# A change to a kernel

A Trainium2 kernel in Tile. Each change is traced through the code before it is run; then its result is given, and at the end why.

## The inputs

From the reference program:

~~~python
D_MODEL = 1024
BATCH = 1
SEQ = 1024
DEPTH = 2
GRID_W = 64
CTX_LEN = 256
N_MIXERS = 3
EPS = 1e-6
F32 = jnp.float32
M_EXPAND = 2
M_DI = M_EXPAND * D_MODEL
M_HEADDIM = 64
M_NH = M_DI // M_HEADDIM
M_NG = 8
M_HPG = M_NH // M_NG
M_NS = 128
M_CONV_W = 5
M_CHUNK = 128
M_CONV_CH = M_DI + 2 * M_NG * M_NS
M_IN = M_DI + M_CONV_CH + 2 * M_NH
A_HEADDIM = 64
A_NH = D_MODEL // A_HEADDIM
A_NKV = 4
A_REP = A_NH // A_NKV
A_W = A_NH * A_HEADDIM
A_KW = A_NKV * A_HEADDIM
A_IN = 2 * A_W + 2 * A_KW
A_QBLOCK = 128
ROPE_BASE = 10000.0
S_DI = D_MODEL
S_GROUP = 16
S_NG = S_DI // S_GROUP
S_P = 64
N_A = (DEPTH + N_MIXERS - 1) // N_MIXERS
N_B = (DEPTH + N_MIXERS - 2) // N_MIXERS
N_C = DEPTH // N_MIXERS
kernel_name = 'hybrid_ssd_gqa_s5_diffusion_trunk'
~~~

The reference program's inputs, by name, type and shape:

~~~text
x: float32 [1, 1024, 1024]
c: float32 [1, 1024]
ctx: float32 [1, 256, 1024]
c_ctx: float32 [1024]
norm_w: float32 [2, 1024]
mod_w: float32 [2, 1024, 3072]
mod_b: float32 [2, 3072]
final_norm_w: float32 [1024]
m_in_w: float32 [1, 1024, 6208]
m_conv_w: float32 [1, 5, 4096]
m_conv_b: float32 [1, 4096]
m_a_log: float32 [1, 2, 32]
m_dt_bias: float32 [1, 2, 32]
m_d: float32 [1, 32]
m_norm_w: float32 [1, 2048]
m_out_w: float32 [1, 2048, 1024]
a_in_w: float32 [1, 1024, 2560]
a_q_norm: float32 [1, 64]
a_k_norm: float32 [1, 64]
a_out_w: float32 [1, 1024, 1024]
s_in_w: float32 [0, 1024, 2048]
s_lambda_re: float32 [0, 2, 64, 64]
s_lambda_im: float32 [0, 2, 64, 64]
s_log_step: float32 [0, 2, 64]
s_b_re: float32 [0, 2, 64, 64, 16]
s_b_im: float32 [0, 2, 64, 64, 16]
s_c_re: float32 [0, 2, 64, 16, 64]
s_c_im: float32 [0, 2, 64, 16, 64]
s_d: float32 [0, 1024]
s_glu_w: float32 [0, 1024, 1024]
s_glu_b: float32 [0, 1024]
s_out_w: float32 [0, 1024, 1024]
~~~

## The kernel

This version passes the check below. Parts that the changes do not touch are left out, as marked.

~~~python
import heapq
from contextlib import ExitStack
from types import SimpleNamespace
import concourse.bass as bass
import concourse.tile as tile
from concourse import mybir
FT = mybir.dt.float32
FR = mybir.dt.float32r
I32 = mybir.dt.int32
AF = mybir.ActivationFunctionType
OP = mybir.AluOpType
AX = mybir.AxisListType
PSUM = bass.MemoryType.PSUM
DRAM = bass.MemoryType.DRAM
D = 1024
NT = 10
TOK = 128 * NT
KT = D // 128
EPS = 1e-6
NEVER = -1e30
NG = 8
UW = TOK + 6
CW = TOK + 2
BLOCKS = ((0, 2), (2, 6), (6, 10))
NBLK = ((0, 256), (256, 768), (768, 1280))
SUM_POOL = (0, 1, 2, 3, 5, 6, 8)
WE = 4
SC_ACT, LO_POOL = (1, 4, 7), (0, 3, 6)
ORDER = [("c", 0, q) for q in range(4)] + [("z", 0, 0)]
for g_ in range(1, 8):
    ORDER += [("c", g_, 0), ("c", g_, 1), ("z", 0, 0)] + [("z", 0, 0)] * (g_ in (2, 4, 6)) + [("c", g_, 2), ("c", g_, 3)]
ORDER += [("z", 0, 0)] * 5
NCH, NLAB = 6, 3
URGENT, LATE, DT_RANK = 30., 40., 15.
SWITCH = {"ACT": (8., 1.28), "PE": (15., .2)}
# ... lines 36 to 44 stand in the diff
        self.free, self.ops, self.turns, self.given = dict(rings), [], {}, {}
    def hold(self, ring):
        self.turns[ring] = self.turns.get(ring, 0) + 1
        return SimpleNamespace(ring=ring, users=0, n=self.turns[ring])
    def count(self, ring):
        return self.turns[ring] - 1
    def turn(self, name):
        self.turns[name] = self.turns.get(name, 0) + 1
        return self.turns[name] % 2
    def op(self, eng, f, after=(), rank=0., us=.38, takes=(), uses=(), table=None, move=MOVE, small=False):
        takes = [(h, sum(x.ring == h.ring for x in takes[:i])) for i, h in enumerate(takes)]
        holds = list({id(h): h for h in (*(h for h, _ in takes), *uses)}.values())
        o = SimpleNamespace(eng=eng, f=f, after=[a for a in after if a], rank=rank, us=us, takes=takes, holds=holds,
                            table=table, end=None, n=len(self.ops), move=.05 if small else move)
        for h in holds:
            h.users += 1
        self.ops.append(o)
        return o
    def order(self):
        todo = {}
        for o in self.ops:
            todo.setdefault(o.eng, []).append(o)
        for q in todo.values():
            q.sort(key=lambda o: (o.rank, o.n))
        busy, table, moved, now, started, events = {e: 0. for e in todo}, {}, 0., 0., [], [0.]
        ends = []
        while any(todo.values()):
# ... lines 72 to 77 left out
            for e, q in todo.items():
                if busy[e] > now + 1e-9:
                    continue
                best = None
                for o in q:
                    if best and o.rank > best[0]:
                        break
                    if any(a.end is None or a.end + (0. if a.eng == e else LINK) > now + 1e-9 for a in o.after):
                        continue
                    if any(self.free[h.ring] <= i or h.ring not in ANY and h.n != self.given.get(h.ring, 0) + i + 1
                           for h, i in o.takes):
                        continue
                    r = o.rank + (SWITCH[e][0] if o.table and o.table != table.get(e) else 0.)
                    if best is None or r < best[0]:
                        best = (r, o)
                if not best:
                    continue
                o = best[1]
                q.remove(o)
                for h, _ in o.takes:
# ... lines 98 to 100 left out
                if o.table and o.table != table.get(e):
                    table[e], us = o.table, us + SWITCH[e][1]
                busy[e] = now + us
                o.end = busy[e]
                if e == "SP":
                    moved = max(moved, o.end) + o.move
                    o.end = moved + LAND
                started.append(o)
# ... lines 109 to 114 left out
def rows(ap, parts):
# ... lines 116 to 118 left out
def emit(tc, A, out):
    nc = tc.nc
    V, S, G, T, Q = nc.vector, nc.scalar, nc.gpsimd, nc.tensor, nc.sync
# ... lines 122 to 124 left out
    BIG = right.enter_context(tc.tile_pool(name="big", bufs=1, side="right"))
# ... lines 126 to 135 left out
    def mm3(o, lh, ll, rh, rl, first, last):
        T.matmul(o, lh, rh, start=first, stop=False)
        T.matmul(o, lh, rl, start=False, stop=False)
        T.matmul(o, ll, rh, start=False, stop=last)
    class Ring:
# ... lines 141 to 144 left out
        def split(self, w):
            hi = self.pool.tile([128, 512], FR, tag="whi", bufs=self.parts, name="whi")
            lo = self.pool.tile([128, 512], FR, tag="wlo", bufs=self.parts, name="wlo")
            S.activation(hi, w, AF.Copy)
# ... lines 149 to 163 left out
    normw = P0.tile([128, 2, KT], FT, name="normw")
    cc = P0.tile([128, KT, 2], FT, name="cc")
# ... lines 166 to 168 left out
    gcol = [P0.tile([128, KT, 2], FT, name=f"gcol{i}") for i in range(2)]
    shcol = [P0.tile([128, KT, 2], FT, name=f"shcol{i}") for i in range(2)]
# ... lines 171 to 179 left out
    def mod_cols(i, shift, scale):
        V.tensor_copy(shcol[i], shift)
        V.scalar_tensor_tensor(gcol[i], scale, 1.0, normw[:, i, :, None].to_broadcast([128, KT, 2]),
                               op0=OP.add, op1=OP.mult)
    def both_parts():
        return [BIG.tile([128, KT, TOK], FR, tag=n, name=n) for n in ("inh", "inl")]
# ... lines 186 to 189 left out
    def psum(tag, shape):
        return PS.tile(shape, FT, tag=tag, bufs=PSN[tag], name=tag)
# ... lines 192 to 206 left out
    plan = Plan({"piece": 20, "xt": 4, "raw": 4, "wraw": 2, "mraw": 2, "wparts": 4, "pj": 2, "ub": 2, "ch": NCH, "zs": 2, "tc": 2,
                 "st": 1, "yd": 1, "yo": 1, "xst": 1, "Bt": 1, "PV": 1, "xw": 3, "tm": 1, "lab": NLAB, "W0": 2, "W1": 2, "es": 3})
    pool, begun = {}, []
    def change(name, **kw):
        def swap():
# ... lines 212 to 214 left out
            begun.append(st)
            pool["now"] = st.enter_context(tc.tile_pool(name=name, bufs=1, **kw))
        return swap
    first = [plan.op("-", change("su"), us=0.)]
    X = {}
    def small(rank, dst, src):
        return plan.op("SP", lambda: Q.dma_start(dst, src), [], rank, small=True)
    def sums():
        hold = [plan.hold(n) for n in ("st", "yo", "yd")]
        t, last = {}, None
        bias = P0.tile([128, 2, 16], FT, name="modbc")
        b = small(-990, bias, A["mod_bc"])
        for i in range(32):
            ch, kt = divmod(i, KT)
            hp = plan.hold("piece")
            def bring(i=i, ch=ch, kt=kt):
                if i == 0:
                    X["spare"] = BIG.tile([128, KT * TOK], FT, tag="inh", name="spare")
                w = X["spare"][:, (i % 20) * 512:(i % 20 + 1) * 512]
                Q.dma_start(w, A["mod_w"][0, kt * 128:(kt + 1) * 128, ch * 512:(ch + 1) * 512])
            def product(i=i, ch=ch, kt=kt):
                if i == 0:
                    t["p"] = [psum(n, [128, 4, 2]) for n in ("st", "yo", "yd", "yd")]
                w = X["spare"][:, (i % 20) * 512:(i % 20 + 1) * 512]
                for c in range(4):
                    T.matmul(t["p"][c][:, ch], w[:, c * 128:(c + 1) * 128], cc[:, kt], start=(kt == 0), stop=(kt == KT - 1))
            a = plan.op("SP", bring, first, -900 + i, takes=[hp])
            last = plan.op("PE", product, [a, last], -900 + i, .9, takes=hold if i == 0 else [], uses=hold + [hp])
        def columns():
# ... lines 244 to 248 left out
            mod_cols(0, m[:, 0:KT], m[:, KT:])
            X["inh"], X["inl"] = both_parts()
        return plan.op("DVE", columns, [last, b], -900, 2.2, uses=hold)
    def normalised(t, rank):
        hold, x = plan.hold("ch" if t < NCH else "xt"), {}
# ... lines 254 to 261 left out
        def mean():
            x["r"] = pool["now"].tile([128, 1], FT, tag="rs", bufs=4, name="rsq")
            V.tensor_scalar(x["r"], x["s"], 1.0 / D, EPS, op0=OP.mult, op1=OP.add)
        a = plan.op("SP", bring, first, rank, takes=[hold], move=1.75)
# ... lines 266 to 268 left out
        a = plan.op("DVE", lambda: V.tensor_scalar(x["t"], x["t"], x["r"], None, op0=OP.mult), [a], rank, 1.0, uses=[hold])
        return x, hold, a
    def modulated(b, xs, cols, rank):
        lo, hi = NBLK[b]
        n, j = hi - lo, int(lo == 0)
        for kt in range(KT):
            bank, raw, t = plan.hold("tc"), plan.hold("raw"), {}
            def turn(kt=kt, t=t):
                t["p"] = psum("tc", [128, 512])
# ... lines 278 to 285 left out
            def high(kt=kt, t=t):
                S.activation(X["inh"][:, kt, lo:hi], t["x"], AF.Copy)
            def low(kt=kt, t=t):
                (G if kt in LO_POOL else V).tensor_tensor(X["inl"][:, kt, lo:hi], t["x"], X["inh"][:, kt, lo:hi].bitcast(FT),
                                                          op=OP.subtract)
            w = n > 256
            a = plan.op("PE", turn, [x[2] for x in xs], rank, .11 * len(xs), takes=[bank], uses=[bank] + [x[1] for x in xs])
# ... lines 293 to 303 left out
    rest = [small(-850 + i, *p) for i, p in enumerate(
        [(convw, A["conv_w"]), (convb, A["conv_b"]), (dtbias, A["dt_bias"]), (a_bc, rows(A["a_log"], 128)), (mnw, A["m_norm_w"])] +
# ... lines 306 to 317 left out
    def step_sizes():
        raw, parts = plan.hold("wraw"), [plan.hold("wparts") for _ in range(2)]
# ... lines 320 to 325 left out
        def high(i):
            t[i] = BIG.tile([128, 4, 2, 64], FR, tag="whi", bufs=4, name="wd")
            S.activation(t[i][:, :, 0], halves(i), AF.Copy)
        def low(i):
            V.tensor_tensor(t[i][:, :, 1], halves(i), t[i][:, :, 0].bitcast(FT), op=OP.subtract)
        a = plan.op("SP", bring, [], DT_RANK - 40, takes=[raw])
        ws = []
        for i in range(2):
            b = plan.op("ACT", lambda i=i: high(i), [a], DT_RANK, .41, takes=[parts[i]], uses=[raw])
            ws.append(plan.op("DVE", lambda i=i: low(i), [b], DT_RANK, .42, uses=[raw, parts[i]]))
        done = []
        for b, (lo, hi) in enumerate(NBLK):
            bank, p, last = plan.hold("pj"), {}, None
            w5 = hi - lo > 256
            for kt in range(KT):
                def product(kt=kt, p=p, lo=lo, hi=hi):
                    if not kt:
                        p["p"] = psum("pj", [128, 512])[:, :hi - lo]
                    w, o = t[kt // 4][:, kt % 4], p["p"]
                    if kt:
                        T.matmul(o[0:64], w[:, 0], X["inl"][:, kt, lo:hi], start=False, stop=False)
                    T.matmul(o, w.rearrange("p a b -> p (a b)"), X["inh"][:, kt, lo:hi], start=(kt == 0), stop=(kt == KT - 1))
                    if not kt:
                        T.matmul(o[0:64], w[:, 0], X["inl"][:, kt, lo:hi], start=False, stop=False)
                last = plan.op("PE", product, [last, ws[kt // 4], ready_in[b, kt]], DT_RANK, .47 if w5 else .43,
# ... lines 351 to 357 left out
            a = step("ACT", bias, [last, rest[2]], .68 if w5 else .47, uses=[bank])
            done.append(step("DVE", both, [a], .68 if w5 else .41, uses=[bank]))
        return done
    def decays(a):
        cs = []
        for c0, c1 in ((0, 8), (8, 10)):
            bank, t = plan.hold("tc"), {}
            def turn(c0=c0, c1=c1, t=t):
                t["p"] = psum("tc", [128, 8, 2, 32])
# ... lines 367 to 372 left out
            b = step("PE", turn, a, .08 * (c1 - c0), takes=[bank])
            cs.append(step("DVE", keep, [b], .7 if c1 - c0 > 4 else .3, uses=[bank]))
        aa = step("ACT", lambda: S.activation(a_bc, a_bc, AF.Exp), [rest[3]], .26, table="exp")
# ... lines 376 to 380 left out
        e = [step("ACT", lambda: S.activation(Y["ex"], Y["ex"], AF.Exp), e, .74, table="exp")]
# ... lines 382 to 386 left out
        for k in range(7, 0, -1):
            fs.append((lambda k=k: V.scalar_tensor_tensor(Y["pp"], Y["pp"], 1.0 / (2 * k + 1), Y["zz"], op0=OP.add, op1=OP.mult), .82))
# ... lines 389 to 393 left out
        for d in range(2):
# ... lines 395 to 400 left out
            dAs.append(step("DVE", rate, dt + [aa] + dAs, .48))
# ... lines 402 to 406 left out
        ln = step("ACT", lambda: S.activation(Y["lnd"], Y["lnd"], AF.Ln), ln, .74, table="ln")
        las = []
        for d, name in ((0, "triu"), (1, "tril")):
            bank, t = plan.hold("tc"), {}
            def cum(d=d, name=name, t=t):
                t["p"] = psum("tc", [128, NT, 32])
# ... lines 413 to 417 left out
            b = step("PE", cum, [dAs[d], tr], .55, takes=[bank])
# ... lines 419 to 436 left out
        a = step("DVE", lambda: V.tensor_tensor(te_t, te_t, Y["lnd"], op=OP.add), te + [ln], .82)
        te = step("ACT", lambda: S.activation(te_t, te_t, AF.Exp), [a], .76, table="exp")
        u = step("DVE", lambda: V.tensor_tensor(u_t, Y["lnd"], Y["la"], op=OP.subtract), las + [ln], .82)
        lac = step("DVE", lambda: V.tensor_copy(tab("lac", [128, NT, 2, 32]).rearrange("p c d h -> p d c h"), Y["la"]), las, .5)
        ls, es = [], []
        for c0, c1 in ((0, 4), (4, 8), (8, 10)):
            bank, t = plan.hold("tc"), {}
            def turn(c0=c0, c1=c1, t=t):
# ... lines 445 to 463 left out
    def load(src, after=(), rank=0., raws="wraw"):
# ... lines 465 to 470 left out
            t["hi"] = BIG.tile([128, 512], FR, tag="whi", bufs=4, name="whi")
            t["lo"] = BIG.tile([128, 512], FR, tag="wlo", bufs=4, name="wlo")
            S.activation(t["hi"], t["w"], AF.Copy)
        def low():
            (G if odd else V).tensor_tensor(t["lo"], t["w"], t["hi"].bitcast(FT), op=OP.subtract)
# ... lines 476 to 480 left out
    def project(ct, rank):
        w = [load(A["w_in"][ct, :, h * 512:(h + 1) * 512], rank=rank + .1 * h) for h in range(2)]
        for b, (lo, hi) in enumerate(NBLK):
            bank, t, last = plan.hold("pj"), {}, None
            def product(kt, t=t, lo=lo, hi=hi):
                if kt == 0:
                    t["p"] = psum("pj", [128, 512])[:, :hi - lo]
                k = slice((kt % 4) * 128, (kt % 4 + 1) * 128)
                ws = w[kt // 4][0]
                mm3(t["p"], ws["hi"][:, k], ws["lo"][:, k], X["inh"][:, kt, lo:hi], X["inl"][:, kt, lo:hi], kt == 0,
                    kt == KT - 1)
            for kt in range(KT):
                last = plan.op("PE", lambda kt=kt, f=product: f(kt), [last, w[kt // 4][2], ready_in[b, kt]], rank + .01 * b,
# ... lines 494 to 498 left out
        for lo, hi, pt, bank, mm in project(16 + ct, rank):
# ... lines 500 to 515 left out
    def z_tile(zt, rank):
        for lo, hi, pt, bank, mm in project(zt, rank):
            hold, t = plan.hold("zs"), {}
            def gate(lo=lo, hi=hi, pt=pt, t=t):
# ... lines 520 to 523 left out
    def mix(g, chs, rank):
# ... lines 525 to 528 left out
        def op(eng, f, after, us, **kw):
            seq[0] += .01
            return plan.op(eng, f, after, rank + seq[0], us, **kw)
# ... lines 532 to 535 left out
        def trans(n, c):
            t0, bank, t = tok0(c), plan.hold("tc"), {}
            def turn():
# ... lines 539 to 555 left out
        def state(i):
            bank, t, mms = plan.hold("st"), {}, []
            for d, c in ((0, i), (1, BORD[i])):
# ... lines 559 to 562 left out
                def product(d=d, c=c):
                    if d == 0:
                        t["st"] = psum("st", [128, 2, 4, 64])
                    T.matmul(flat(t["st"][:, d]), s["Bt"][:, c, :], flat(t[d]), start=True, stop=True)
# ... lines 567 to 580 left out
                pv[0] = op("DVE", lambda: V.tensor_tensor(s["PV"][:, i], t["tm"], t["st"], op=OP.add), [a] + mms, .68,
                           uses=[ht, hPV, bank])
# ... lines 583 to 608 left out
            a = op("DVE", lambda: V.tensor_tensor(t["w", 0], t["w", 0], t["w", 1], op=OP.add), [w[1] for w in ws], .75,
                   uses=[w[0] for w in ws])
            a = op("DVE", lambda: V.tensor_tensor(t["w", 0], t["w", 0], t["cb"][:, None, :].to_broadcast([128, 4, 128]),
                                                  op=OP.mult), [a, b], .68, uses=[ws[0][0], bank])
# ... lines 613 to 639 left out
        def y_out(bi, q):
# ... lines 641 to 644 left out
            for d in range(2):
# ... lines 646 to 655 left out
                def outer(d=d, cs=cs):
                    t["y"] = psum("yo", [128, 512])
# ... lines 658 to 662 left out
                e = op("SP", bring, third + [e_op], .8, takes=[he])
                a = op("PE", outer, [pv[0], ac], .23 * len(cs), takes=[hy], uses=[hPV, hc])
                a = op("DVE", weigh, [a, e], .68 if n > 256 else .28, uses=[he, hy])
                last = g == NG - 1 and bi == 2
                eng, E, us = ("DVE", V, .75) if last else ("POOL", G, 1.5)
# ... lines 668 to 675 left out
                if bi == 0 or d == 1:
                    def store(d=d, lo=lo, hi=hi):
                        (S if last else Q).dma_start(y_d[2 * g + q, :, k0 + lo:k0 + hi], t["e", d][:, lo:hi])
                    op("SP", store, [a], .38, uses=[he])
# ... lines 680 to 698 left out
    def mod_later(n, q, rank):
        i, ch = LATER[n]
        both = range(1 + (n < 6))
        for kt in (2 * q, 2 * q + 1):
# ... lines 703 to 711 left out
            a = plan.op("SP", bring, third, rank - 20, takes=[raw])
# ... lines 713 to 720 left out
        b = plan.op("SP", bias, third, rank, takes=[hr], small=True)
        last = []
        for j in both:
# ... lines 724 to 727 left out
            def high(j=j, w=w):
                w["hi"] = BIG.tile([128, 512], FR, tag="whi", bufs=4, name="whi")
                w["lo"] = BIG.tile([128, 512], FR, tag="wlo", bufs=4, name="wlo")
                S.activation(w["hi"], macc[j], AF.Copy)
            def low(j=j, w=w):
                V.tensor_tensor(w["lo"], macc[j], w["hi"].bitcast(FT), op=OP.subtract)
            def total(w=w):
                w["p"] = psum("tc", [128, 512])
                T.matmul(w["p"], onesr, w["hi"], start=True, stop=False)
                T.matmul(w["p"], onesr, w["lo"], start=False, stop=True)
            def keep(k=k, w=w):
                S.activation(t["r"][k:k + 1], w["p"][k:k + 1], AF.Copy)
# ... lines 740 to 744 left out
            last.append(a)
            a = plan.op("PE", total, [a], rank, .47, takes=[bank], uses=[hp])
            a = plan.op("ACT", keep, [a], rank, .59, uses=[bank, hr])
            plan.op("SP", store, [a], rank, uses=[hr])
        done[0] = last[-1]
    chs, rank, zts = {}, 0., iter(range(16))
    for kind, g, q in ORDER:
        rank += 10
        if kind == "z":
            z_tile(next(zts), rank)
            continue
        chs.setdefault(g, []).append(conv_tile((2 * g, 2 * g + 1, 16 + g, 24 + g)[q], rank))
# ... lines 757 to 767 left out
    M2 = p2.enter_context(tc.tile_pool(name="m2", bufs=1, reuse_waits="tile"))
    work = [M2.tile([128, 5, 1024], FT, tag=n, name=f"work{n}") for n in ("kh", "kl")]
    work.append(M2.tile([128, 3, 1024], FT, tag="vv", name="workvv"))
    def psum(tag, shape):
        return PS.tile(shape, FT, tag=tag, bufs={"ob": 6, "tr": 2}[tag], name=tag)
    with ExitStack() as st:
# ... lines 774 to 780 left out
        plan = Plan({**rings, "wa": 4, "wb": 4, "wraw": 2, "ob": 6, "tr": 2, "graw": 2, "wg": 4, "sq": 2, "ss": 4, "xn": 3, "rot": 2, "xd": 4,
                     "qs": 2, "sg": 2})
        BLK2 = ((0, 4), (4, 7), (7, 10))
        Z, rows_in, cols_in = {}, [], []
        def context_rows():
            a = [plan.op("SP", lambda i=i: Q.dma_start(rt1[2 * i:2 * i + 2], m_d[:, (i + 1) * 1024:(i + 2) * 1024]), [], 125, small=True)
                 for i in range(2)]
            gs = [plan.op("SP", lambda j=j: Q.dma_start(gts[j], rows(m_d[j, 0:1024], 128)), [], 126, move=1.75) for j in range(2)]
            hold, t = plan.hold("tr"), {}
            def turn():
                t["p"] = psum("tr", [128, KT, 4])
                for kt in range(KT):
                    T.transpose(t["p"][:, kt, :], rt1[:, kt * 128:(kt + 1) * 128], ident[0:4, 0:4])
            rows_in.extend(gs)
            b = plan.op("PE", turn, a, 990, .6, takes=[hold])
            cols_in.append(plan.op("DVE", lambda: mod_cols(1, t["p"][:, :, 0:2], t["p"][:, :, 2:4]), [b], 1000, .5, uses=[hold]))
        def weights(b, kt, h, R):
# ... lines 798 to 803 left out
            def high():
                t["hi"] = own.pool.tile([128, 512], FR, tag="whi", bufs=4, name="whi")
                t["lo"] = own.pool.tile([128, 512], FR, tag="wlo", bufs=4, name="wlo")
                S.activation(t["hi"], t["w"], AF.Copy)
            def low(E):
                E.tensor_tensor(t["lo"], t["w"], t["hi"].bitcast(FT), op=OP.subtract)
            Z["w"] = a = plan.op("SP", bring, [], R - 45, takes=[raw])
# ... lines 811 to 814 left out
        def gated(b, kt, R):
# ... lines 816 to 824 left out
            def high():
                t["h"] = S2.tile([128, 512], FR, tag=f"yh{k}", bufs=1, name="yh")[:, :n]
                t["l"] = S2.tile([128, 512], FR, tag=f"yl{k}", bufs=1, name="yl")[:, :n]
                S.activation(t["h"], t["yt"], AF.Copy, scale=mnw[:, kt:kt + 1])
            def low():
                V.scalar_tensor_tensor(t["l"], t["yt"], mnw[:, kt:kt + 1], t["h"].bitcast(FT), op0=OP.mult, op1=OP.subtract)
            a = plan.op("SP", bring, [], R - 50, us=.76, takes=[hy], move=2 * MOVE)
# ... lines 832 to 834 left out
            q = Z.get(("acc", b), Z.get(("acc read", b - 2)))
            if kt == 0:
                Z["acc", b] = plan.op("ACT", lambda: S.activation(acc, t["yt"], AF.Square), [a, q], R - 20, .6, uses=[hy])
            else:
                s = plan.op("ACT", lambda: S.activation(t["zt"], t["yt"], AF.Square), [a], R - 20, .6, uses=[hy])
                Z["acc", b] = plan.op("POOL", lambda: G.tensor_tensor(acc, acc, t["zt"], op=OP.add), [s, q], R - 10, 1.47 if wide else 1.13,
                                      uses=[hy])
            return t, hh, l
        def products(b):
            b0, b1 = BLK2[b]
            banks = {(t, h): plan.hold("ob" if b1 - t < 4 else "tr") for t in range(b0, b1) for h in range(2)}
            po, last = {}, {}
            for kt in range(16):
# ... lines 848 to 850 left out
                for t in range(b0, b1):
                    def product(t=t, kt=kt, y=y, ws=ws):
                        k = slice((t - b0) * 128, (t - b0 + 1) * 128)
                        for h in range(2):
                            if not kt:
                                po[t, h] = psum("ob" if b1 - t < 4 else "tr", [128, 512])
                            w = ws[h][0]
                            mm3(po[t, h], y["h"][:, k], y["l"][:, k], w["hi"], w["lo"], kt == 0, kt == 15)
                    bs = [banks[t, h] for h in range(2)]
                    last[t] = plan.op("PE", product, [last.get(t), ly] + [w[2] for w in ws], R + t - b0, 1.38, takes=[] if kt else bs,
                                      uses=bs + [hh] + [w[1] for w in ws])
            Z["last"] = list(last.values())
            for t in range(b0, b1):
# ... lines 864 to 868 left out
                def right(t=t, h1=h1):
                    S.activation(h1[:, 512:], po[t, 1], AF.Copy)
                a = plan.op("DVE", left, [last[t]] + rows_in, R - 700, .68, takes=[hold], uses=[banks[t, 0]])
                c = plan.op("ACT", right, [last[t]], R - 700, .6, uses=[banks[t, 1], hold])
                c = plan.op("POOL", lambda h1=h1, g=g: G.tensor_tensor(h1[:, 512:], h1[:, 512:], g[:, 512:], op=OP.mult), [c] + rows_in, R - 700,
                            1.46, uses=[hold])
                Z["h1", t] = (h1, hold, [a, c])
        def turn_half(t, xt, h):
            p = psum("tr", [128, 4, 128])
# ... lines 878 to 886 left out
        def parts_of(t, h):
# ... lines 888 to 890 left out
            return (lambda: S.activation(ih, w, AF.Copy)), (lambda: V.tensor_tensor(il, w, ih.bitcast(FT), op=OP.subtract))
# ... lines 892 to 896 left out
        def closing(b):
# ... lines 898 to 900 left out
            def total():
                t["p"] = psum("tr", [128, 4])
# ... lines 903 to 909 left out
            a = Z["acc read", b] = plan.op("PE", total, [Z["acc", b]], R - 400, .5, takes=[bank])
# ... lines 911 to 913 left out
            for i in range(b0, b1):
                R = 1000 * (b + 1) + 60 * (i - b0)
                h1, hold, done = Z["h1", i]
# ... lines 917 to 925 left out
                def mean1(x=x):
                    x["r"] = M2.tile([128, 1], FT, tag="rs", bufs=3, name="rsq")
                    V.tensor_scalar(x["r"], x["s"], 1.0 / D, EPS, op0=OP.mult, op1=OP.add)
                a = plan.op("SP", bring, [], R - 60, takes=[hx], move=1.75)
                a = plan.op("DVE", plus, [a, root] + done, R, 1.74, uses=[hx, hold])
                if i >= 2:
                    Z["stored"] = plan.op("SP", lambda i=i, h1=h1: Q.dma_start(h1_d[i - 2], h1), [a], R, uses=[hold], move=1.75)
# ... lines 933 to 935 left out
                a = plan.op("ACT", lambda x=x, xt=xt, h1=h1: S.activation(xt, h1, AF.Copy, scale=x["r"]), [a], R, 1.05, uses=[hx, hold])
                for h in range(2):
                    bank, hw, p = plan.hold("tr"), plan.hold(f"w{h}"), {}
                    def turn(i=i, h=h, xt=xt, p=p):
                        p["p"] = turn_half(i, xt, h)
                    c = plan.op("PE", turn, [a], R, .44, takes=[bank, hw], uses=[hx])
# ... lines 942 to 946 left out
                    Z.setdefault(("in", i), []).append(c)
# ... lines 948 to 954 left out
        L = {}
        HEAD = 3000
# ... lines 957 to 962 left out
        opened = plan.op("-", other_pool, Z["last"], HEAD, us=0.)
# ... lines 964 to 968 left out
        cleared = plan.op("-", keys_place, [opened, Z["stored"], *(o for t in range(7, 10) for o in Z["in", t])], HEAD, us=0.)
        def norm_weights():
            for i, n in enumerate(("q_norm", "k_norm")):
                Q.dma_start(L["qkn"][:, i], rows(A[n], 128))
        a = plan.op("SP", norm_weights, [opened], HEAD, us=.76, small=True)
        b = plan.op("SP", lambda: Q.dma_start(L["rope"], A["rope"]), [opened], HEAD, move=1.75)
        scaled = plan.op("DVE", lambda: V.tensor_scalar(L["qkn"][:, 0], L["qkn"][:, 0], 0.125, None, op0=OP.mult), [a], HEAD + 10, .1)
        tabs = []
        for i in range(2):
# ... lines 978 to 984 left out
            c = [plan.op("POOL", cosines, [scaled, b, *tabs], HEAD + 20 + 40 * i, 1.1)]
            c += [plan.op("POOL", lambda x=x, y=y, f=sines: f(x, y), [scaled, b, *tabs], HEAD + 20 + 40 * i, .5) for x in range(2) for y in range(2)]
            tabs = tabs + c
        def split(ring, own, src, R, wide_low):
# ... lines 989 to 992 left out
            def high():
                t["hi"] = own().tile([128, 512], FR, tag="whi", bufs=4, name="whi")
                t["lo"] = own().tile([128, 512], FR, tag="wlo", bufs=4, name="wlo")
                S.activation(t["hi"], t["w"], AF.Copy)
            def low(E):
                E.tensor_tensor(t["lo"], t["w"], t["hi"].bitcast(FT), op=OP.subtract)
            a = plan.op("SP", bring, [opened] if ring == "wg" else [], R - 60, takes=[raw])
            a = plan.op("ACT", high, [a], R - 40, .63, takes=[parts], uses=[raw])
            a = plan.op(*(("POOL", lambda: low(G), [a], R - 30, 1.5) if wide_low else ("DVE", lambda: low(V), [a], R - 30, 1.0)), uses=[raw, parts])
            return t, parts, a
        def in_parts(t, k):
            sl = slice(t * 128, (t + 1) * 128)
            return inh[:, k, sl], inl[:, k, sl]
        def group(j, tiles, R, finish):
            banks, po, last = {t: plan.hold("ob") for t in tiles}, {}, {}
            for kt in range(KT):
                r = R + 14 * kt
                w, parts, got = split("wa", lambda: BIG, A["wqkv"][j, :, kt * 512:(kt + 1) * 512], r, kt % 2 == 1)
                for i, t in enumerate(tiles):
                    def product(t=t, kt=kt, w=w):
                        if not kt:
# ... lines 1014 to 1020 stand in the diff
        def heads(p, made, bank, t, which, R):
            x = {}
            hs, hss, hn, hd = plan.hold("sq"), plan.hold("ss"), plan.hold("xn"), plan.hold("xd")
            def tile4(tag, n):
                return L["s3"].tile([128, 4, 64], FT, tag=tag, bufs=n, name=tag)
            def square():
                x["sq"] = tile4("sq", 2)
                S.activation(flat(x["sq"]), p(), AF.Square)
            def total():
                x["ss"] = L["s3"].tile([128, 4], FT, tag="ss", bufs=4, name="ss")
                V.tensor_reduce(x["ss"], x["sq"], AX.X, OP.add)
            def mean():
                x["r"] = L["s3"].tile([128, 4], FT, tag="rh", bufs=4, name="rsq")
# ... lines 1034 to 1056 left out
                a = plan.op("DVE", lambda: V.tensor_tensor(x["xd"], x["xd"], x["rot"], op=OP.add), [a, b], R, .43, uses=[hd, hr])
            bank = plan.hold("tr")
            def across():
                x["pt"] = psum("tr", [128, 2, 128])
                for h in range(2):
                    T.transpose(x["pt"][:, h, :], flat(x["xd"][:, 2 * h:2 * h + 2]), ident)
            return x, plan.op("PE", across, [a], R, .25, takes=[bank], uses=[hd]), bank
        def put_q(j, t, x, made, bank, R):
            hold = plan.hold("qs")
            def high():
                x["qs"] = L["s3"].tile([128, 2, 2, 128], FR, tag="st", bufs=2, name="qs")
                S.activation(x["qs"][:, 0], x["pt"], AF.Copy)
# ... lines 1069 to 1074 left out
            a = plan.op("DVE", lambda: V.tensor_tensor(x["qs"][:, 1], x["pt"], x["qs"][:, 0].bitcast(FT), op=OP.subtract), [a], R, .43,
                        uses=[bank, hold])
            stored.setdefault((j, t), []).append(plan.op("SP", store, [a], R, us=1.5, uses=[hold], move=1.))
        def put_k(t, x, made, bank, R):
# ... lines 1079 to 1082 left out
            def high():
                for a in range(2):
                    S.activation(parts(0)[1][a], x["pt"][a * 64:(a + 1) * 64], AF.Copy)
# ... lines 1086 to 1094 left out
            keyed.extend([plan.op("DVE", lambda: other(0), [a], R + 5, .8), plan.op("DVE", lambda: other(1), [b], R + 5, .8)])
        stored, keyed = {}, []
        def queries_of(j):
            def finish(t, p, made, bank, R):
                for h in range(2):
                    put_q(2 * j + h, t, *heads(lambda h=h: p()[:, h * 256:(h + 1) * 256], made, bank, t, 0, R + 6 * h), R + 6 * h)
            return finish
        def keys_values(t, p, made, bank, R):
            keyed.append(plan.op("ACT", lambda: S.activation(L["vv"][:, t], p()[:, 256:512].rearrange("p (a b) -> p a b", a=4), AF.Copy),
                                 [made, cleared], R, .4, uses=[bank]))
            put_k(t, *heads(lambda: p()[:, 0:256], made, bank, t, 1, R), R)
        wgs = {}
        def gate(m, b, R):
            lo, hi = NBLK[1 + b]
            if m not in wgs:
                wgs[m] = [split("wg", lambda: L["s3"], A["wg"][m, :, h * 512:(h + 1) * 512], R + 14 * h, h == 1) for h in range(2)]
            bank, hold, t = plan.hold("ob"), plan.hold("sg"), {}
            place = plan.count("sg") % 2
            def product(q):
                if not q:
                    t["p"] = psum("ob", [128, 512])
                for kt in range(2 * q, 2 * q + 2):
                    k, w = slice((kt % 4) * 128, (kt % 4 + 1) * 128), wgs[m][kt // 4][0]
# ... lines 1118 to 1124 stand in the diff
            plan.op("SP", lambda: Q.dma_start(sg_d[m, :, lo - 256:hi - 256], L["sg"][:, place]), [a], R + 30, uses=[hold])
        qs3 = [[M2.tile([128, 512], FR, tag=f"q{u}{i}", name="q") for i in range(3)] for u in range(2)]
        first_row = M2.tile([128, 128], FR, name="first_row")
        def empty_rows(q):
            G.memset(q[2].bitcast(FT), 0.0)
        def load_queries(u, q):
            b, p = units[u]
            for i in range(2):
                Q.dma_start(q[i].bitcast(FT), q_d[i, 2 * p:2 * p + 2, :, b * 512:(b + 1) * 512].rearrange("h d t -> (h d) t"))
        HALF = [slice(h * 64, (h + 1) * 64) for h in range(2)]
        def max_tile(o, u, q, i):
            kv, half, c, kh = units[u][1] // 2, i // 5, i % 5, L["kh"]
            for qt in ((2 * half + c // 2,) if c < 4 else (2 * half, 2 * half + 1)):
                lo, hi = (c % 2 * 512, c % 2 * 512 + 512) if c < 4 else (1024, 1280)
                for h, r in enumerate(HALF):
                    T.matmul(o[h][:, (qt % 2) * 256:(qt % 2 + 1) * 256] if c == 4 else o[h],
                             q[0][r, qt * 128:(qt + 1) * 128], kh[r, kv, lo:hi], start=True, stop=True)
        def max_place(mx, i):
            half, c = i // 5, i % 5
            return mx[:, :, 2 * half + c // 2, c % 2] if c < 4 else mx[:, :, 2 * half:2 * half + 2, 2]
        nms = [M2.tile([128, 64], FT, name=f"nm{i}") for i in range(2)]
        def max_tiles(u):
            return M2.tile([128, 2, 4, 3], FT, tag="mx", bufs=2, name="mx"), \
                nms[u % 2], M2.tile([8, 128], FR, tag="mt", bufs=2, name="mt")
        def largest(nm, mx):
            V.tensor_reduce(nm[:, 0:8], mx.rearrange("p h q c -> p (h q) c"), AX.X, OP.max, negate=True)
        def shift_row(q, mt):
            for h in range(2):
                Q.dma_start(q[2][h * 64:h * 64 + 1].bitcast(FT), mt[4 * h:4 * h + 4].bitcast(FT))
        units = [(b, p) for b in range(2) for p in range(8)]
        def first_steps():
            V.tensor_scalar(first_row, ones, ident[:, 0:1], None, op0=OP.mult)
            V.tensor_scalar(first_row[64:128], ones[64:128], ident[64:128, 64:65], None, op0=OP.mult)
        def empty_tiles():
            for u in range(2):
                empty_rows(qs3[u])
            for nm in nms:
# ... lines 1162 to 1206 stand in the diff
        kh, kl, vv = L["kh"], L["kl"], L["vv"]
    p2_ps.close()
    right.close()
    right = ExitStack()
    WO = right.enter_context(tc.tile_pool(name="wo", bufs=1, side="right", reuse_waits="tile"))
    early = [WO.tile([128, WE, D], FR, name=n) for n in ("woh", "wol")]
    with ExitStack() as st:
        PS = st.enter_context(tc.tile_pool(name="ps4", bufs=1, space=PSUM, reuse_waits="tile"))
        S4 = st.enter_context(tc.tile_pool(name="s4", bufs=1, reuse_waits="tile"))
        def psum(tag, shape):
            return PS.tile(shape, FT, tag=tag, bufs={"sc": 3, "ot": 1, "dn": 1}[tag], name=tag)
        def pair():
            return psum("sc", [128, 2, 512])
        NP, NU = 6, len(units)
        plan = Plan({"q": 3, "sc": 3, "ot": 1, "dn": 1, "P": NP, "accP": 1, "accV": 1, "mx": 2, "rb": 2, "sg": 2, "ob": 2, "wr": 4})
        qs3.append([S4.tile([128, 512], FR, name=f"q2{i}") for i in range(3)])
        at = [S4.tile([128, 8, 512], FT, name=f"at{i}") for i in range(2)]
        setup = plan.op("POOL", lambda: empty_rows(qs3[2]), [], -1000, .6)
# ... lines 1225 to 1227 left out
        def pe(when, *args, **kw):
            turns.append((when, len(turns), plan.op("PE", *args, **kw)))
            return turns[-1][2]
        def queries(u):
# ... lines 1232 to 1237 left out
            brought[u] = plan.op("SP", lambda: load_queries(u, qs3[u % 3]), [setup] if u == 2 else [], 100 * u - 390, .8, takes=[held[u]],
                                 move=1.8)
        def maxima(u):
            x, q, R = qs3[u % 3], held[u], 100 * u - 130
            hm, t, rs = plan.hold("mx"), {}, []
            for i in range(10):
                hs = plan.hold("sc")
                def scores(i=i):
                    t[i] = pair()
                    max_tile([t[i][:, h] for h in range(2)], u, x, i)
                def reduce(i=i):
                    if not i:
                        t["m"] = max_tiles(u)
                    o = t[i].rearrange("p h (q k) -> p h q k", q=2) if i % 5 == 4 else t[i]
                    V.tensor_reduce(max_place(t["m"][0], i), o, AX.X, OP.max)
                a = pe(5 * u - 8 + i // 2 + (.2, .4)[i % 2], scores, [brought[u]], R, .24, takes=[hs], uses=[q], table="rows")
                rs.append(plan.op("DVE", reduce, [a], R + 10 * i - 60, 1.22, takes=[] if i else [hm], uses=[hs, hm]))
            a = plan.op("DVE", lambda: largest(t["m"][1], t["m"][0]), rs, R + 30, .25, uses=[hm])
            hs = plan.hold("dn")
            def turn():
                t["p"] = psum("dn", [128, 512])[0:64, 0:128]
                T.transpose(t["p"], t["m"][1], ident)
            a = pe(5 * u - 3 + .52, turn, [a], R, .12, takes=[hs], uses=[hm], table="cols")
            a = plan.op("ACT", lambda: S.activation(t["m"][2], t["p"][0:8], AF.Copy), [a], R - 100, .27, uses=[hm, hs])
            shifts[u] = plan.op("SP", lambda: shift_row(x, t["m"][2]), [a], R - 100, .8, uses=[hm, q], small=True)
        def unit(u):
            b, p = units[u]
            kv, R, t = p // 2, 100 * u, {}
            x, q = qs3[u % 3], held[u]
            ho, hg, ha = plan.hold("ot"), plan.hold("sg"), {e: plan.hold("acc" + e[0] if e == "POOL" else "accV") for e in ("POOL", "DVE")}
            sums = {"POOL": [], "DVE": []}
            def gate():
                t["g"] = S4.tile([128, 512], FT, tag="sg", bufs=2, name="sg")
                Q.dma_start(t["g"], sg_d[p, :, b * 512:(b + 1) * 512])
            def add_up(*tiles, e, rank):
                if len(tiles) == 1:
                    return
                E, (k0, e0, h0), (kt, e1, h1), two = G if e == "POOL" else V, tiles[0], tiles[-1], len(tiles) == 2
# ... lines 1276 to 1281 left out
            g = plan.op("SP", gate, [], R, takes=[hg])
            pv = None
            for j in range(5):
                kts = (2 * j, 2 * j + 1)
                hp = [plan.hold("P") for _ in kts]
                es = []
                for i, kt in enumerate(kts):
                    hs = plan.hold("sc")
                    def scores(kt=kt):
                        o = t["s", kt] = pair()
                        k = slice(kt * 128, (kt + 1) * 128)
                        for n in range(4):
                            for h, r in enumerate(HALF):
                                T.matmul(o[:, h], (first_row[r] if n == 3 else (kh, kl, kh)[n][r, kv, k]), x[(0, 0, 1, 2)[n]][r],
                                         start=(n == 0), stop=(n == 3))
# ... lines 1297 to 1299 left out
                    a = pe(5 * u + j + (.1, .3)[i], scores, [brought[u], shifts[u]], R, .95, takes=[hs], uses=[q], table="rows")
                    last_scores[:] = [a]
                    es.append(plan.op("ACT", expo, [a], R + 10 * kt, 1.05, takes=[hp[i]], uses=[hs]))
                def values(kts=kts):
                    if not kts[0]:
                        t["o"] = psum("ot", [128, 512])
                    for kt in kts:
                        for h in range(2):
                            T.matmul(t["o"][h * 64:(h + 1) * 64], vv[:, kt, kv], t["P", kt][:, h * 512:(h + 1) * 512],
                                     start=(kt == 0), stop=(kt == NT - 1))
                pv = pe(5 * u + j + 1.5, values, es + [pv], R, 1.72, takes=[] if j else [ho], uses=[ho] + hp, table="cols")
                for i, kt in enumerate(kts):
                    e = "POOL" if kt in SUM_POOL else "DVE"
                    sums[e].append((kt, es[i], hp[i]))
                    add_up(*sums[e], e=e, rank=R + 10 * kt + 10)
            hd, hb, he = plan.hold("dn"), plan.hold("rb"), plan.hold("ob")
            a = plan.op("DVE", lambda: V.tensor_tensor(t["DVE"], t["DVE"], t["POOL"], op=OP.add), [t["aPOOL"], t["aDVE"]], R + 110, 1.3,
                        uses=list(ha.values()))
            def out_of():
                t["b"] = S4.tile([128, 512], FT, tag="ob", bufs=2, name="ob")
                S.activation(t["b"], t["o"], AF.Copy)
            ev = plan.op("ACT", out_of, [pv], R + 60, .6, takes=[he], uses=[ho])
            def divisors():
                t["d"] = psum("dn", [128, 512])
                for h in range(2):
                    T.matmul(t["d"][h * 64:(h + 1) * 64], ones[:, 0:64], t["DVE"][:, h * 512:(h + 1) * 512], start=True, stop=True)
            def keep():
                t["r"] = S4.tile([128, 512], FT, tag="rb", bufs=2, name="rb")
                S.activation(t["r"], t["d"], AF.Copy)
            a = pe(5 * u + (6.6 if u < NU - 1 else 5.6), divisors, [a], R, .87, takes=[hd], uses=[ha["DVE"]], table="cols")
# ... lines 1330 to 1332 left out
            finished[u] = plan.op("DVE", lambda: V.tensor_tensor(at[b][:, p], t["b"], t["r"], op=OP.mult), [a, ev], R + 90, .66,
                                  uses=[hb, he])
        for u in range(NU):
            queries(u)
            if u > 1:
                maxima(u)
# ... lines 1339 to 1341 left out
        for x, y in zip(turns, turns[1:]):
            y[2].after.append(x[2])
# ... lines 1344 to 1348 left out
        for kt in range(KT):
            for h in range(2):
# ... lines 1351 to 1359 left out
                a = plan.op("SP", bring, [], R - 80 if kt < WE else 100 * NU - 150 + kt, takes=[raw])
                a = plan.op("ACT", lambda t=t, f=part: S.activation(f(0), t["w"], AF.Copy), [a] + after, R, .63, uses=[raw])
# ... lines 1362 to 1366 left out
        def table(i, src):
            def bring():
                tabs[i] = S4.tile([128, 1024], FT, tag="acc" + ("POOL", "DVE")[i], bufs=1, name="tab")
                Q.dma_start(tabs[i], rows(src, 128))
            return plan.op("SP", bring, [], 100 * NU + 200, takes=[plan.hold(("accP", "accV")[i])], move=1.75)
        in_tabs = [table(0, m_d[0, 3072:4096]), table(1, A["final_norm_w"])]
        def project_out(t):
# ... lines 1374 to 1378 left out
            def high():
                x["h"] = p_tile(FR).rearrange("p (k t) -> p k t", k=KT)
                S.activation(x["h"], src, AF.Copy)
            def low():
                x["l"] = p_tile(FR).rearrange("p (k t) -> p k t", k=KT)
# ... lines 1384 to 1387 left out
            for kt in range(KT):
                def product(kt=kt):
                    if not kt:
                        x["p"] = pair()
                    for h in range(2):
                        cc_ = slice(h * 512, (h + 1) * 512)
                        wh, wl = [(early[i][:, kt, cc_] if kt < WE else late()[i][:, kt - WE, cc_]) for i in range(2)]
                        mm3(x["p"][:, h], x["h"][:, kt], x["l"][:, kt], wh, wl, kt == 0, kt == KT - 1)
                mm = plan.op("PE", product, [mm, wparts[kt, 0], wparts[kt, 1]], R + kt, 1.38, takes=[] if kt else [hs], uses=[hs, hh, hl],
                             table="full")
            h1, ho = [plan.hold("sg") for _ in range(2)], [plan.hold("rb") for _ in range(2)]
# ... lines 1399 to 1402 left out
            b1 = plan.op("SP", bring, [], R, takes=h1, move=1.75)
            sq = []
            for h in range(2):
# ... lines 1406 to 1418 left out
                sq.append(plan.op("ACT", square, [a], R, .9, uses=[ho[h], h1[h]]))
            a = plan.op("DVE", lambda: V.tensor_tensor(x["s"][:, 0:1], x["s"][:, 0:1], x["s"][:, 1:2], op=OP.add), sq, R, .3)
            def mean():
                x["r"] = S4.tile([128, 1], FT, tag="rs", bufs=3, name="rsq")
# ... lines 1423 to 1425 left out
            for h in range(2):
                c2 = slice(h * 512, (h + 1) * 512)
                e = plan.op("DVE", lambda h=h, c2=c2: V.scalar_tensor_tensor(x["o", h], x["o", h], x["r"], tabs[1][:, c2], op0=OP.mult,
                                                                            op1=OP.mult), [a, in_tabs[1]], R, .66, uses=[ho[h]])
                plan.op("SP", lambda h=h, c2=c2: Q.dma_start(out[t * 128:(t + 1) * 128, c2], x["o", h]), [e], R, uses=[ho[h]])
# ... lines 1431 to 1473 left out
def kernel(**inputs):
# ... lines 1475 to 1479 left out
    for name, a in layout(inputs).items():
        arrays["in_" + name] = a
        A[name] = nc.dram_tensor("in_" + name, a.shape, mybir.dt.from_np(a.dtype), kind="ExternalInput").ap()
    out = nc.dram_tensor("out", (1024, D), FT, kind="ExternalOutput").ap()
# ... lines 1484 to 1487 left out
~~~

## The check

Each version is built for the chip and then run in the instruction-level simulator with its race detector on. The run must end, and the outputs must be finite and agree with the reference within bounds. A version can fail by a data race, a semaphore race, a deadlock, NaN or inf, wrong values, a read of memory that it has not written, or a refusal by the build. The simulator fills memory that was never written with NaN and refuses most reads of bytes that still belong to an earlier tile. Tile gives a tile its slot at its first write; tiles of one tag take their slots in the order in which the code first writes them, while other ready work may be reordered; a deadlock over slots is found when the kernel is built.

## Change 1, to the kernel above

~~~diff
--- before.py
+++ after.py
@@ -36,9 +36,9 @@
 LINK, MOVE, LAND = .5, .9, 2.6
 ANY = ("tc", "wparts", "pj", "sc", "dn", "tr", "ob", "sq", "ss", "xn", "rot", "xd")
 BORD = (1, 0, 9, 8, 7, 6, 5, 4, 3, 2)
-ORDER3 = [("q", 0, range(2, 6)), ("gate",), ("q", 0, range(6, 10)), ("gate",), ("kv", 2, range(0, 4)), ("gate",), ("kv", 2, range(4, 7)), ("gate",),
-          ("kv", 2, range(7, 10)), ("gate",), ("maxima", 0), ("gate",), ("gate",), ("gate",), ("q", 1, range(2, 6)),
-          ("gate",), ("maxima", 1), ("gate",), ("gate",), ("gate",), ("q", 1, range(6, 10))] + [("gate",)] * 4
+ORDER3 = [(("q", 0), range(2, 6)), "gate", (("q", 0), range(6, 10)), "gate", (("kv", 2), range(0, 4)), "gate", (("kv", 2), range(4, 7)), "gate",
+          (("kv", 2), range(7, 10)), "gate", (0, 0), "gate", (0, 2), "gate", (0, 4), "gate", (0, 6), (("q", 1), range(2, 6)),
+          (0, 8), "gate", (1, 0), "gate", (1, 2), "gate", (1, 4), (("q", 1), range(6, 10)), (1, 6), "gate", (1, 8), "gate", "gate", "gate"]
 STEP_B = {c: i for i, c in enumerate(BORD)}
 class Plan:
     def __init__(self, rings):
@@ -1014,7 +1014,7 @@
                             po[t] = psum("ob", [128, 512])
                         xh, xl = in_parts(t, kt)
                         mm3(po[t], xh, xl, w["hi"], w["lo"], kt == 0, kt == KT - 1)
-                    last[t] = plan.op("PE", product, [last.get(t), got, *Z["in", t]], r + 3 * i, .69, takes=[] if kt else [banks[t]],
+                    last[t] = plan.op("PE", product, [last.get(t), got, *Z["in", t], *then], r + 3 * i, .69, takes=[] if kt else [banks[t]],
                                       uses=[banks[t], parts])
             for i, t in enumerate(tiles):
                 finish(t, lambda t=t: po[t], last[t], banks[t], R + 14 * KT + 12 * i)
@@ -1118,7 +1118,7 @@
                     mm3(t["p"], w["hi"][:, k], w["lo"][:, k], inh[:, kt, lo:hi], inl[:, kt, lo:hi], kt == 0, kt == KT - 1)
             a = None
             for q in range(4):
-                a = plan.op("PE", lambda q=q: product(q), [a, wgs[m][q // 2][2]] + [o for x in range(lo // 128, hi // 128) for o in Z["in", x] if not q],
+                a = plan.op("PE", lambda q=q: product(q), [a, wgs[m][q // 2][2]] + [o for x in range(lo // 128, hi // 128) for o in Z["in", x] if not q] + then,
                             R + 7 * q, 1.38, takes=[] if q else [bank], uses=[bank, wgs[m][q // 2][1]])
             a = plan.op("ACT", lambda: S.activation(L["sg"][:, place], t["p"], AF.Silu), [a, cleared], R + 30, .6, takes=[hold], uses=[bank],
                         table="silu")
@@ -1162,45 +1162,50 @@
                 G.memset(nm, 0.0)
         plan.op("DVE", first_steps, [], HEAD + 300, .9)
         emptied = plan.op("POOL", empty_tiles, [], HEAD + 300, 1.3)
-        def first_maxima(u, R):
-            hold, t, rs = None, {}, []
-            came = plan.op("SP", lambda: load_queries(u, qs3[u]), [emptied, *(o for x in range(2, 6) for o in stored[0, x])], R - 60, .8, move=1.8)
-            for i in range(0, 10, 2):
-                banks = [plan.hold("ob") for _ in range(4)]
-                def scores(i=i):
-                    if not i:
-                        t["m"] = max_tiles(u)
-                    for n in range(2):
-                        t[i + n] = [psum("ob", [128, 512]) for h in range(2)]
-                        max_tile(t[i + n], u, qs3[u], i + n)
-                def reduce(i, h):
-                    o, m = t[i][h], max_place(t["m"][0], i)
-                    V.tensor_reduce(m[:, h:h + 1] if i % 5 < 4 else m[:, h], o.rearrange("p (q k) -> p q k", q=2) if i % 5 == 4 else o,
-                                    AX.X, OP.max)
-                a = plan.op("PE", scores, [came, *keyed], R + 10 * i, .5, takes=banks, uses=banks, table="rows")
+        maxed, then = [dict(rs=[]) for _ in range(2)], []
+        def first_maxima(u, i, R):
+            t = maxed[u]
+            banks = [plan.hold("ob") for _ in range(4)]
+            def scores():
+                if not i:
+                    t["m"] = max_tiles(u)
                 for n in range(2):
-                    for h in range(2):
-                        rs.append(plan.op("DVE", lambda i=i + n, h=h, f=reduce: f(i, h), [a], R + 10 * i, .68, uses=[banks[2 * n + h]]))
-            a = plan.op("DVE", lambda: largest(t["m"][1], t["m"][0]), [*rs, emptied], R + 110, .2)
+                    t[i + n] = [psum("ob", [128, 512]) for h in range(2)]
+                    max_tile(t[i + n], u, qs3[u], i + n)
+            def reduce(i, h):
+                o, m = t[i][h], max_place(t["m"][0], i)
+                V.tensor_reduce(m[:, h:h + 1] if i % 5 < 4 else m[:, h], o.rearrange("p (q k) -> p q k", q=2) if i % 5 == 4 else o, AX.X, OP.max)
+            if not i:
+                t["came"] = plan.op("SP", lambda: load_queries(u, qs3[u]), [emptied, *(o for x in range(2, 6) for o in stored[0, x])], HEAD + 400, .8,
+                                    move=1.8)
+            a = plan.op("PE", scores, [t["came"], *keyed], R, .7, takes=banks, uses=banks)
+            then[:] = [a]
+            t["rs"] += [plan.op("DVE", lambda n=n, h=h: reduce(i + n, h), [a], R, .68, uses=[banks[2 * n + h]]) for n in range(2) for h in range(2)]
+            if i < 8:
+                return
+            a = plan.op("DVE", lambda: largest(t["m"][1], t["m"][0]), [*t["rs"], emptied], R, .2)
             bank = plan.hold("tr")
             def turn():
                 t["p"] = psum("tr", [64, 128])
                 T.transpose(t["p"], t["m"][1], ident)
-            a = plan.op("PE", turn, [a], R + 110, .15, takes=[bank])
-            a = plan.op("ACT", lambda: S.activation(t["m"][2], t["p"][0:8], AF.Copy), [a], R + 110, .27, uses=[bank])
-            plan.op("SP", lambda: shift_row(qs3[u], t["m"][2]), [a], R + 110, .8, small=True)
+            a = plan.op("PE", turn, [a], R, .15, takes=[bank])
+            a = plan.op("ACT", lambda: S.activation(t["m"][2], t["p"][0:8], AF.Copy), [a], R, .27, uses=[bank])
+            plan.op("SP", lambda: shift_row(qs3[u], t["m"][2]), [a], R, .8, small=True)
         turns = [(m, b) for m in range(8) for b in range(2)]
         turns[:4] = [(0, 0), (1, 0), (0, 1), (1, 1)]
         R = HEAD
         for what in ORDER3:
-            if what[0] == "gate":
+            if what == "gate":
                 gate(*turns.pop(0), R)
                 R += 28
-            elif what[0] == "maxima":
-                first_maxima(what[1], R)
+            elif isinstance(what[0], int):
+                first_maxima(*what, R)
+                continue
             else:
-                group(what[1], what[2], R, keys_values if what[1] == 2 else queries_of(what[1]))
-                R += 14 * KT * len(what[2]) // 4
+                (kind, j), tiles = what
+                group(j, tiles, R, keys_values if kind == "kv" else queries_of(j))
+                R += 14 * KT * len(tiles) // 4
+            then[:] = []
         with tc.manual_schedule():
             for f in plan.order():
                 f()
~~~

### Trace

Step 1. The hunks in order.
- Hunk 1: `ORDER3` is rewritten. Groups become `(("q", 0), range)`, gates become bare strings, and the two whole maxima steps become ten pairs `(u, i)`.
- Hunk 2: the group's PE products gain `*then`.
- Hunk 3: the gate's PE products gain `+ then`.
- Hunk 4: `first_maxima(u, i, R)` now handles two score tiles per call, with state in `maxed[u]`, four "ob" PSUM banks per call, tags "mx" and "mt", and one "tr" bank at the end. The driver loop is rewritten around `turns`, `R` and `then`.

Step 2. Dispatch of the new items. `what == "gate"` on a tuple is False, so tuples pass on. For `(0, 2)`, `what[0]` is the int 0, and `first_maxima(*what, R)` gets u=0, i=2. For `(("q", 0), range(2, 6))`, `what[0]` is a tuple; `(kind, j), tiles = what` gives "q", 0 and the range. For `("kv", 2)`, `kind == "kv"` selects `keys_values` with j=2, as the old `what[1] == 2` did. Every item takes the right branch.

Step 3. Does `then` exist, and is it captured safely? It is bound before the driver loop, and `group` and `gate` are called only from that loop. `Plan.op` builds `after=[a for a in after if a]`, a fresh list, so the later `then[:] = []` cannot empty an earlier op's dependencies. In `gate` the conditional belongs to the comprehension, so `+ then` applies on every q. The names are sound.

Step 4. State across calls: can `t["m"]` be read before it exists? The scores of i=0 set it; the reduces of i=2 use it. All ten calls ask for four "ob" banks, and for one u they wait on the same `t["came"]` and on `keyed`. (0,0) has rank R, and (0,2) has R+28 because a gate lies between. `order` sorts the PE queue by rank and takes the lowest ready one, so whenever (0,2) could run, (0,0) could too, and goes first. For (1,4) and (1,6) a group lies between, which adds 112. `largest` waits on all twenty reduces in `t["rs"]`. The lambda binds n and h, while i, t and banks are per-call locals, so no late binding goes astray.

Step 5. Inputs of the score matmuls. At (0,0) all three kv groups have been planned, so `*keyed` holds all ten tiles' key ops. The load for u=0 waits on `stored[0, x]` for x 2 to 5, which the first q group filled; `units[0]` is (0,0), reading columns 0:512, and `units[1]` is (0,1), reading heads 2 and 3, also made by `put_q(0, ...)`. `emptied` is waited on as well. The bytes read here have writers.

Step 6. Bank use. Ring "ob" holds 6; one maxima step takes 4, a group of four takes 4, a gate takes 1. Could they wait on each other in a cycle? Gates and groups wait on the preceding maxima scores; those wait only on earlier stores and keys, and their banks are released by DVE reduces with no further wait. The following group of four starts after `then`, one bank at a time, and its finishers need "tr" and other rings, not maxima. No cycle appears. The two heads h use row halves 0:64 and 64:128 of the array, and write `o[0]` and `o[1]`, separate one-bank tiles, so different row tiles do not share a bank, the condition the Trainium skill's PSUM page warns about. For c=4 two matmuls write disjoint halves of one bank, from one row tile, and neither accumulates.

Step 7. How many gates are now planned? `turns` is 8 × 2 = 16 pairs; the reordered first four stay four. The old list: line one 4, line two one after the last kv and three after maxima 0, total 8; line three one, then three, total 12; plus `[("gate",)] * 4`, total 16.

The new list: line one has gates after q, q, kv, kv, making 4. Line two: after the last kv (5), after (0,0) (6), after (0,2) (7), after (0,4) (8); (0,6) is followed directly by the q group. Line three: after (0,8) (9), after (1,0) (10), after (1,2) (11); (1,4) is followed by the q group; after (1,6) (12); after (1,8) three more, 13, 14, 15. The total is 15.

Step 8. Follow the missing one. `turns.pop(0)` runs 15 times. The first four are (0,0), (1,0), (0,1), (1,1); the fifth is (2,0); the fifteenth is (7,0). (7,1) stays in `turns`. No assertion on an empty `turns` is in the printed loop. The gate's only store is `Q.dma_start(sg_d[m, :, lo - 256:hi - 256], L["sg"][:, place])`, with `NBLK[1 + b]`; for b=1 that is 768 to 1280, hence columns 512:1024. So `sg_d[7, :, 512:1024]` gets no write from gate (7,1). No other printed line writes `sg_d`; its declaration stands in lines left out.

Step 9. Is that block read? `units` has (b, p) for b in 0..1 and p in 0..7; u=15 is (1,7). `unit(15)` plans `Q.dma_start(t["g"], sg_d[p, :, b * 512:(b + 1) * 512])`, that is `sg_d[7, :, 512:1024]`, and `NU = len(units)` is 16. So the DMA fetches 128 × 512 words that nothing in this kernel wrote. The simulator holds NaN there, and a gated product would carry it to `at[1][:, 7]` and into output rows 512 to 1023. The line combining `t["g"]` is among those left out, but the load itself is printed and unconditional.

Step 10. Remaining places. The two `q` groups of j=1 still cover tiles 2..5 and 6..9; j=0 covers both; kv covers 0..9. The maxima pairs cover i=0,2,4,6,8 for both u. `turn` waits on `largest`, and `shift_row` on the ACT copy. Only the gate count is off.

Step 11. Weighing. The reordering and its dependencies hold up. Certain on every schedule is that gate block (7,1) is never computed while unit 15 loads it. The forecast is a read of never-written DRAM; if the load itself goes unreported, the same bytes would surface as NaN in the output, so E is the near alternative.

Verdict before the run: it reads memory that it has not written, or goes out of bounds (chance of passing: 3 in 100).

### Result

The version produced NaN or inf.

~~~text
NonfiniteError: sg_d_69 has 65536 nan elements, 100%
~~~

## Trying a fix

Steps 7 to 9 found this fault: 65536 is 128 × 512, the whole block `sg_d[7, :, 512:1024]` that unit 15 loads, hence 100%. `ORDER3` must supply a sixteenth "gate"; its tail takes it without moving any maxima step or group.

~~~diff
--- before.py
+++ after.py
@@ -39,5 +39,5 @@
 ORDER3 = [(("q", 0), range(2, 6)), "gate", (("q", 0), range(6, 10)), "gate", (("kv", 2), range(0, 4)), "gate", (("kv", 2), range(4, 7)), "gate",
           (("kv", 2), range(7, 10)), "gate", (0, 0), "gate", (0, 2), "gate", (0, 4), "gate", (0, 6), (("q", 1), range(2, 6)),
-          (0, 8), "gate", (1, 0), "gate", (1, 2), "gate", (1, 4), (("q", 1), range(6, 10)), (1, 6), "gate", (1, 8), "gate", "gate", "gate"]
+          (0, 8), "gate", (1, 0), "gate", (1, 2), "gate", (1, 4), (("q", 1), range(6, 10)), (1, 6), "gate", (1, 8)] + ["gate"] * 4
 STEP_B = {c: i for i, c in enumerate(BORD)}
 class Plan:
~~~

The list now holds 4, 4, 4 and 4 gates, so the sixteenth `turns.pop(0)` yields (7, 1) and the missing block is stored. The gate reuses `wgs[7]` and takes one "ob" bank and one "sg" place, as its predecessors do. No tile size grows. What remains is a fault that the NaN hid, in the split maxima, their slots or their order; the trace found none there. Chance of passing: 90 in 100.

The patched version passed the check.

The run confirms that one more gate is enough for this check; the patched version was not run on a chip. The patch cures the fault: block (7, 1) is now computed and stored before unit 15 needs it. It gives up none of the split maxima, the `then` dependencies or their places in the list, and adds no order beyond the missing gate's own. The fault that the forecast allowed for behind the NaN did not appear.

## Why change 1 failed

The rule comes from the code: `turns` pairs 8 values of m with 2 of b, `units` loads the same 16 blocks, and `gate(*turns.pop(0), R)` runs once per `"gate"` entry, so the entries have to number 16. Before the change the list had exactly 16, and nothing else protected the last block. A chip would be harmed too, since the load would bring whatever DRAM held there into the last unit's gate; not run.

The trace in hindsight. The cause was right; the kind of failure was the near alternative. Steps 7 to 9 decided it. Step 11 expected a read of never-written DRAM to be reported and named NaN as its alternative, but placed that in the output, while the message reports it in `sg_d` itself.

Step 6 is false in "those wait only on earlier stores and keys": `came` also waits on `emptied`, as step 5 had said. It changes no verdict.

Step 9's path from `t["g"]` to the output rests on left-out lines. The patched version keeps the new `then` dependencies and the split maxima with their four banks per call, and passes, so they are not what failed.

To carry over. When a hand-written schedule list is rewritten and each entry pops one work item, count the entries against the items and follow any leftover to the DMA that loads its block.
